# A change to a kernel

A Trainium2 kernel in Tile. Each change is traced through the code before it is run; then its result is given, and at the end why.

## The inputs

From the reference program:

~~~python
D_MODEL = 1024
BATCH = 1
SEQ = 1024
DEPTH = 1
D_MIX = D_MODEL
D_POOL = D_MIX // 2
POOL_WINDOWS = (2, 4, 8, 16)
N_POOL_GROUPS = len(POOL_WINDOWS)
POOL_GROUP = D_POOL // N_POOL_GROUPS
HEAD_DIM = 64
D_ATTN = D_MIX - D_POOL
N_HEADS = D_ATTN // HEAD_DIM
N_KV_HEADS = 2
GQA_GROUP = N_HEADS // N_KV_HEADS
D_KV = N_KV_HEADS * HEAD_DIM
WINDOW = 128
BLOCK = 128
IN_WIDTHS = (D_POOL, D_POOL, D_ATTN, D_KV, D_KV, D_ATTN)
D_IN = sum(IN_WIDTHS)
EPS = 1e-6
NEG_INF = -1e30
CHUNK = 64
Q_BLOCK = 128
H_FOX = 8
H_CHK = 8
W_FOX = H_FOX * HEAD_DIM
W_CHK = H_CHK * HEAD_DIM
LEFT_CHUNKS = 8
MAX_REL = 128
N_REL = 2 * MAX_REL + 1
N_BRANCH = 2
D_FF = 4 * D_MODEL
NEG = -1e30
N_IN = 3 * W_FOX + H_FOX + 3 * W_CHK + N_BRANCH * D_MODEL
SPLITS = tuple(np.cumsum([W_FOX, W_FOX, W_FOX, H_FOX, W_CHK, W_CHK, W_CHK]).tolist())
_drawn_inputs = setup_inputs
def setup_inputs(seed=0):
    out = dict(first_inputs(seed))
    for name, value in second_inputs(seed + 1).items():
        if name != "x":
            out[name + "_2"] = value
    return out
def setup_inputs(seed=0):
    import zlib
    import numpy as np
    out = dict(_drawn_inputs(seed))
    spreads = {}
    factors = {'attn_sinks': 5.432,
     'norm1_2': 8.0,
     'rel_bias_2': 3.264,
     'norm2_2': 3.597,
     'final_norm_2': 2.673}
    for name, (base, spread) in spreads.items():
        noise = np.random.default_rng([zlib.crc32(name.encode()), seed]).standard_normal(out[name].shape)
        drawn = base * np.exp(spread * noise) if base else spread * noise
        out[name] = __import__('jax').numpy.asarray(drawn.astype(out[name].dtype))
    for name, factor in factors.items():
        out[name] = (out[name] * factor).astype(out[name].dtype)
    return out
~~~

## The kernel

This version passes the check below. Parts that the changes do not touch are left out, as marked.

~~~python
import heapq
import math
from collections import deque
from contextlib import ExitStack
import concourse.bass as bass
import concourse.tile as tile
from concourse import mybir
from concourse.masks import make_identity
from concourse._compat import with_exitstack
F32 = mybir.dt.float32
F32R = mybir.dt.float32r
I32 = mybir.dt.int32
# ... lines 13 to 16 left out
D = 1024
# ... lines 18 to 22 left out
class Emit:
    def __init__(self, ctx, tc, a):
        self.tc, self.nc, self.a = tc, tc.nc, a
        pool = lambda n, b, **kw: ctx.enter_context(tc.tile_pool(name=n, bufs=b, **kw))
        self.cp = pool("const", 1)
        self.up = pool("half", NU)
        self.sp = pool("row", 6)
        self.st = pool("stat", 12)
        self.mmp = pool("mm", 2, space=PSUM)
        self.ssp = pool("ss", 1, space=PSUM)
        self.tp = pool("tp", 2, space=PSUM)
        self.op = pool("oo", 2, space=PSUM)
        self.t = 0.0
        self.seq = 0
        self.heap = []
        self.pending = {}
        self.streams = []
        self.dense, self.wide, self.turn = False, False, 0
    def at(self, dt, fn, tag=None):
        self.seq += 1
        heapq.heappush(self.heap, (self.t + dt, self.seq, fn, tag))
        if tag is not None:
            self.pending[tag] = (self.t + dt, self.seq)
    def _pop(self):
        _, q, fn, tag = heapq.heappop(self.heap)
# ... lines 48 to 50 left out
    def need(self, tag):
        while tag in self.pending:
            self._pop()
    def flush(self):
        while self.heap:
            self._pop()
# ... lines 57 to 62 left out
    def u(self, dt=F32, name="u"):
        return self.up.tile([128, 512], dt, name=name, tag="u")
    def row(self, name="r"):
        return self.sp.tile([128, 1040], F32, name=name, tag="r")
    def stat(self, n=4, name="st"):
        return self.st.tile([128, 8], F32, name=name, tag="st")
    def mmt(self):
        self.turn += 1
        if self.wide:
            pool, tag = ((self.mmp, "mm"), (self.op, "O"), (self.tp, "T"))[self.turn % 3]
            return pool.tile([128, 512], F32, name="mm" + tag, tag=tag)
        if self.dense and self.turn % 2:
            return self.op.tile([128, 512], F32, name="mmo", tag="O")
        return self.mmp.tile([128, 512], F32, name="mm", tag="mm")
    def mm(self, out, lhsT, rhs, start, stop, skip=False):
        self.nc.tensor.matmul(out=out, lhsT=lhsT, rhs=rhs, start=start, stop=stop, skip_group_check=skip)
        n = rhs.shape[-1]
        self.pe(max(106.0, n / 2.4 + 3))
# ... lines 81 to 83 left out
    def hi(self, out, in_):
        self.nc.scalar.copy(out, in_)
    def lo(self, out, in0, hi, eng=None):
        (eng or self.nc.vector).tensor_tensor(out=out, in0=in0, in1=hi.bitcast(F32), op=ALU.subtract)
    def rstd(self, ss, n=1):
# ... lines 89 to 93 left out
class Weights:
    def __init__(self, e):
        self.e, self.specs, self.raw, self.parts = e, [], {}, {}
        self.index, self.n_dma, self.n_split = {}, 0, 0
        self.ahead_split, self.ahead_dma = 1, 3
        self.boost = {}
        self.goal, self.next, self.gap = -1, 0.0, 2300.0
        e.streams.append(self)
    def add(self, name, halves):
        self.index[name] = len(self.specs)
        self.specs.append((name, halves))
# ... lines 105 to 107 left out
        tiles = []
        for src, k in self.specs[i][1]:
# ... lines 110 to 112 left out
        self.raw[i] = tiles
# ... lines 114 to 126 left out
    def want(self, i_split, i_dma, goal=-1):
        n = len(self.specs)
        while self.n_dma <= min(max(i_dma, i_split, goal), n - 1):
            self._dma()
        self.goal = max(self.goal, min(goal, n - 1))
        while self.n_split <= min(i_split, n - 1):
            self._split()
    def get(self, name, ahead=None, half=0):
        i = self.index[name]
        a = self.boost.get(half and (name, half) or name, self.ahead_split) if ahead is None else ahead
        self.want(i, i + max(a, self.ahead_dma), i + a)
        return self.parts[name]
    def pop(self, name):
        return self.parts.pop(name)
class Stream:
    def __init__(self, e, gap):
        self.e, self.steps, self.pos, self.goal, self.next, self.gap = e, [], 0, 0, 0.0, gap
        self.mark = {}
        e.streams.append(self)
    def add(self, fn, key=None):
        self.steps.append(fn)
        if key is not None:
            self.mark[key] = len(self.steps)
    def _one(self):
        fn, self.steps[self.pos] = self.steps[self.pos], None
        self.pos += 1
        fn()
    def tick(self):
        if self.pos < min(self.goal, len(self.steps)) and self.e.t >= self.next:
            self._one()
            self.next = self.e.t + self.gap
    def need(self, key, ahead):
        i = self.mark[key]
        while self.pos < i:
            self._one()
        self.goal = max(self.goal, i + ahead)
class Filler:
    def __init__(self, items):
        self.items = deque(items)
        self.left = sum(i[1] for i in items)
        self.done = set()
        self.cur = None
    def step(self):
        while True:
            if self.cur is None:
                if not self.items:
                    return None
                key, _, fn, *ready = self.items[0]
                if ready and not ready[0]():
                    return None
                self.items.popleft()
                self.cur = (key, fn())
            try:
                d = next(self.cur[1])
                self.left -= d
                return d
            except StopIteration:
                self.done.add(self.cur[0])
                self.cur = None
# ... lines 186 to 199 left out
def run(gen):
    for _ in gen:
        pass
class Group:
    def __init__(self, e, kind, h, G, needs=()):
        self.e, self.kind, self.h, self.G, self.needs = e, kind, h, G, needs
        self.qs = list(range(4 * G, 4 * G + 4))
# ... lines 207 to 212 left out
        if kind == "swa":
            banks = [(0, 2), (1, 3)] if G == 0 else [(4, 6), (3, 5, 7)]
        elif G == 0:
            banks = [(0,), (1, 3), (2,)]
        elif kind == "fox":
            banks = [(0,), (1,), (2,), (3,), (4,), (5, 7), (6,)]
        else:
            banks = [(3,), (4,), (2, 0), (5, 7), (1, 6)]
        self.banks = []
        for bank in banks:
# ... lines 223 to 228 left out
        self.tiles = [self.qs[0:2], self.qs[2:4]] if pair else [[i] for i in self.qs]
        self.pair = pair
        self.sb = {}
        self.ready = {}
        self.nb, self.na = len(self.banks), len(self.tiles)
@with_exitstack
def block_kernel(ctx: ExitStack, tc: tile.TileContext, a: dict):
    e = Emit(ctx, tc, a)
    nc = e.nc
    W = Weights(e)
    ctx.enter_context(tc.manual_schedule())
    V, ACT, POOL, SY = nc.vector, nc.scalar, nc.gpsimd, nc.sync
# ... lines 241 to 247 left out
    def rowhalf(w, kt, ch):
        return (w[kt * 128:(kt + 1) * 128, ch * 512:(ch + 1) * 512].unsqueeze(1), 1)
    W.add("k", colunit(w_in, 1536))
    W.add("v", colunit(w_in, 1664))
    W.add("q0", colunit(w_in, 1024))
    for c, n in FILL1:
        if c not in "oh":
            nm, c0 = {"a": ("ag", 1792), "q": ("q", 1024), "u": ("u", 0), "g": ("pg", 512)}[c]
            W.add(nm + n, colunit(w_in, c0 + 128 * int(n)))
    for ch in range(2):
        for j in range(4):
            W.add(f"wo{ch}{j}", [rowhalf(a["w_out"][0], kt, ch) for kt in (2 * j, 2 * j + 1)])
    W.add("va0", colunit(w_in2, 1024, 256))
    W.add("ka0", colunit(w_in2, 512))
    W.add("qa0", colunit(w_in2, 0))
    fill2 = []
    for p in range(8):
# ... lines 265 to 269 left out
        if p == 1:
            fill2.append(("va1", 1024 + 256, "v"))
        if p == 3:
            fill2.insert(len(fill2) - 2, ("vc0", 1544 + 1024, "v"))
        if p == 5:
            fill2.append(("vc1", 1544 + 1024 + 256, "v"))
        for j in range(2):
            fill2.append((f"g{2 * p + j}", 3080 + 128 * (2 * p + j), "g"))
    for name, c, kind in fill2:
        W.add(name, colunit(w_in2, c, 256 if kind == "v" else 128))
# ... lines 280 to 288 stand in the diff
        eng.dma_start(out=r[:, 0:D], in_=x_d[t * 128:(t + 1) * 128, :])
        return r
    gains = cp.tile([128, 3, 8], F32, name="gains")
    def load_gain(i, n):
        SY.dma_start(out=gains[:, i], in_=a[n][0].rearrange("(k p) -> p k", p=128))
    xr = {t: load_x(t, SY) for t in range(2)}
    W.want(-1, 0)
    load_gain(0, "norm_pre")
    xr.update({t: load_x(t, SY) for t in range(2, 4)})
    W.want(-1, 1)
    xr.update({t: load_x(t, SY) for t in range(4, 6)})
    W.want(-1, 2)
# ... lines 301 to 311 left out
    POOL.memset(e.mhalf, -0.5)
    def load_consts():
        load_gain(1, "norm1_2")
        load_gain(2, "norm2_2")
        SY.dma_start(out=sinks, in_=a["attn_sinks"].to_broadcast([128, 8]))
        SY.dma_start(out=dist, in_=a["c_dist"])
        SY.dma_start(out=ratio, in_=a["c_ratio"])
        SY.dma_start(out=pscale, in_=a["pool_scale"][0].rearrange("(k p) -> p k", p=128))
        SY.dma_start(out=fb[:, 0:8], in_=a["forget_bias_2"].to_broadcast([128, 8]))
# ... lines 321 to 324 left out
        POOL.affine_select(out=tri, in_=ones, pattern=[[1, 128]], compare_op=ALU.is_ge, fill=0.0, base=0, channel_multiplier=-1)
        V.tensor_scalar(out=pscale, in0=pscale, scalar1=0.5, scalar2=None, op0=ALU.mult)
        V.tensor_scalar(out=nsinks, in0=sinks, scalar1=-1.0, scalar2=None, op0=ALU.mult)
    def sumsq(src, acc):
        j = e.ssp.tile([128, 1024], F32, name="junk", tag="S")
        n = src.shape[-1]
        ACT.activation(j[:, 0:n], src, AF.Square, accum_out=acc)
# ... lines 332 to 334 left out
            ps = e.tp.tile([128, 512], F32, name="tp", tag="T")
# ... lines 336 to 341 left out
            def f(ps=ps, h=h, l=l, g=g):
                V.scalar_tensor_tensor(out=l, in0=ps, scalar=g, in1=h.bitcast(F32), op0=ALU.mult, op1=ALU.subtract)
# ... lines 344 to 346 left out
        for half in range(2):
            for k in range(KT):
                del hT[key, half, k]
    def g_T(name, half, key, evac, pop=False, ahead=None):
        parts = W.get(name, ahead, half)
        ps = e.mmt()
        for k in range(KT):
            wh, wl = parts[k // 4]
# ... lines 355 to 366 left out
        yield from g_T(name, 1, key, evac, pop=True)
# ... lines 368 to 375 left out
    def split(src, key=None, dt=0.0, store=None, eng=None):
        h, l = e.u(F32R, "sh"), e.u(F32R, "sl")
        e.at(dt, lambda: e.hi(h, src))
        e.at(dt + 600, lambda: e.lo(l, src, h, eng), key)
        return h, l
# ... lines 381 to 391 left out
                def f(q=q, r=r, hi_r=hi_r, lo_r=lo_r, sc=scales[j]):
                    V.scalar_tensor_tensor(out=q[lo_r], in0=ps[r], scalar=sc, in1=q[hi_r].bitcast(F32),
                                           op0=ALU.mult, op1=ALU.subtract)
# ... lines 395 to 419 left out
            def f(kh=kh, kl=kl, r=r, j=j):
                ACT.copy(kh[64:128], ps[r])
                V.tensor_tensor(out=kl[0:64], in0=ps[r], in1=kh[0:64].bitcast(F32), op=ALU.subtract)
# ... lines 423 to 428 left out
    def v_finish1(half):
        ps = e.tp.tile([128, 512], F32, name="tp", tag="T")
# ... lines 431 to 433 left out
        for j in range(2):
            v = e.u(F32R, "v")
            vv = v.rearrange("p (a d) -> p a d", d=128)
            src = ps[:, j * 256:(j + 1) * 256].rearrange("p (a d) -> p a d", d=64)
            ACT.copy(vv[:, :, 0:64], src)
            def f(vv=vv, src=src):
                V.tensor_tensor(out=vv[:, :, 64:128], in0=src, in1=vv[:, :, 0:64].bitcast(F32), op=ALU.subtract)
# ... lines 441 to 445 left out
    def g_V(kind, g, t, last):
        name = f"v{kind[0] if kind == 'chk' else 'a'}{g}"
        parts = W.get(name)
        half, c = t // 4, slice((t % 4) * 128, (t % 4) * 128 + 128)
        ps = e.mmt()
        for k in range(KT):
            wh, wl = parts[k // 2]
# ... lines 453 to 463 left out
        src = ps[:, 0:256].rearrange("p (a d) -> p a d", d=64)
        ACT.copy(vv[:, :, 0:64], src)
        def f():
            V.tensor_tensor(out=vv[:, :, 64:128], in0=src, in1=vv[:, :, 0:64].bitcast(F32), op=ALU.subtract)
# ... lines 468 to 473 left out
    cb, cT = {}, [None]
# ... lines 475 to 483 left out
        POOL.affine_select(out=d[:, w - 128:w], in_=d[:, w - 128:w], pattern=[[-1, 128]], compare_op=ALU.is_ge,
                           fill=NEG, base=0, channel_multiplier=1)
# ... lines 486 to 488 left out
    def att_A(g, n):
        ps = e.ssp.tile([128, 1024], F32, name="S", tag="S")
        todo = [att_S(g, i, ps, 512 * (i % 2) if g.pair else 0) for i in g.tiles[n]]
        t = 100
        for w, f1, f2, f3, i in todo:
# ... lines 494 to 496 left out
            t3 = t + w * 0.83 + 400
# ... lines 498 to 500 left out
    def att_S(g, i, ps, off):
# ... lines 502 to 514 left out
        for half in range(2):
            lo, hi = max(k0, 512 * half), min(k1, 512 * half + 512)
# ... lines 517 to 523 left out
        src = ps[:, k0 + off:k1 + off]
# ... lines 525 to 552 left out
        def f3():
# ... lines 554 to 568 left out
        for kb, qs, o in entries:
# ... lines 570 to 580 left out
        ps = e.tp.tile([128, 512], F32, name="tp", tag="T")
        entries, w = g.banks[n]
        for kb, qs, o in entries:
# ... lines 584 to 597 left out
    def o_done(g):
# ... lines 599 to 602 left out
        dst = OT[kind, p, G]
        tmp = e.u(name="otmp")
        O = g.O
# ... lines 606 to 615 left out
    def steps(groups):
        prev = None
        for g in list(groups) + [None]:
# ... lines 619 to 622 left out
            while ia < na or ib < nb:
                if ib >= nb or (ia < na and ia * nb <= ib * na * 1.25):
                    order.append(("A", ia))
                    ia += 1
                else:
                    order.append(("B", ib))
                    ib += 1
            for w, n in order:
                if w == "A":
                    yield (g.needs if n == 0 else ()), est["S"]
                    att_A(g, n)
                else:
                    t = max([prev.ready[i] for _, qs, _ in prev.banks[n][0] for i in qs] + [est["T"][0]])
                    if n == 2:
                        t = max(t, est["O"][0])
                    yield (), t
                    att_B(prev, n)
            prev = g
        while pts:
            yield (), e.t + 1500
            att_PV()
    def weave(groups, filler, keep):
        n = sum(g.na + g.nb for g in groups) + 2
        for needs, t in steps(groups):
            t0 = e.t
            filler.ensure(needs)
# ... lines 649 to 654 stand in the diff
            sumsq(xt, ss[:, j:j + 1])
        else:
            jn = e.up.tile([128, 1024], mybir.dt.bfloat16, name="junk", tag="u")
            V.scalar_tensor_tensor(out=jn, in0=xt, scalar=1.0, in1=xt, op0=ALU.mult, op1=ALU.mult,
                                   accum_out=ss[:, j:j + 1])
    def prep_scale(r, j, t, eng):
        xt = xr[t][:, 0:D]
        if eng is ACT:
            ACT.activation(xt, xt, AF.Copy, scale=r[:, j:j + 1])
        else:
            V.tensor_scalar(out=xt, in0=xt, scalar1=r[:, j:j + 1], scalar2=None, op0=ALU.mult)
    def transpose_quarter(half, qd, xs, gi, key):
        c = slice(256 * qd, 256 * qd + 256)
        bank = {}
        def some(kk, js):
            if kk not in bank:
                bank[kk] = (e.tp if kk % 2 else e.op).tile([128, 512], F32, name="tq", tag="T" if kk % 2 else "O")
            for k2 in range(2):
                for j in js:
                    k = 2 * kk + k2
                    e.tr(bank[kk][:, 256 * k2 + 128 * j:256 * k2 + 128 * j + 128],
# ... lines 676 to 678 left out
        yield 872.0
        for kk in range(4):
            some(kk, (1,))
            ps = bank[kk]
            for k2 in range(2):
# ... lines 684 to 688 left out
                src = ps[:, 256 * k2:256 * k2 + 256]
                ACT.activation(h[:, c], src, AF.Copy, scale=g)
                def f(h=h, l=l, g=g, src=src):
                    V.scalar_tensor_tensor(out=l[:, c], in0=src, scalar=g, in1=h[:, c].bitcast(F32),
                                           op0=ALU.mult, op1=ALU.subtract)
                e.at(300, f, (key, half, k) if qd else (key, half, k, 0))
            yield 436.0
    def g_Tq(name, half, qd, key, ps):
        parts = W.get(name)
        c2 = slice(256 * qd, 256 * qd + 256)
        for k in range(KT):
            wh, wl = parts[k // 4]
# ... lines 701 to 707 left out
    def interleave(main, side, start, every):
        side, n = side(), 0
        for _ in main:
            t = start()
            if side is not None and t is not None and e.t >= t:
                n += 1
                if n % every == 0:
                    try:
                        next(side)
                    except StopIteration:
                        side = None
        if side is not None:
            run(side)
# ... lines 721 to 738 left out
    for _ in range(2):
        next(kq)
    prep_scale(r2, 0, 2, V)
    for _ in range(3):
# ... lines 743 to 751 left out
    for _ in range(4):
# ... lines 753 to 760 left out
    for _ in range(2):
# ... lines 762 to 775 left out
        SY.dma_start(out=r.rearrange("p (g f) -> p g f", g=4), in_=a["pool_w"][0].rearrange("g p f -> p g f"))
# ... lines 777 to 791 left out
    def pool_sums(g):
        src = ut.pop(g)
# ... lines 794 to 800 left out
        V.tensor_tensor(out=cur[:, 16:32], in0=cur[:, 16:32], in1=ratio[:, 16 * g:16 * g + 16], op=ALU.mult)
        V.scalar_tensor_tensor(out=cur[:, 16:1040], in0=cur[:, 16:1040], scalar=1.0 / w, in1=src[:, 16:1040],
                               op0=ALU.mult, op1=ALU.subtract)
        for half in range(2):
# ... lines 805 to 808 left out
        for half in halves:
# ... lines 810 to 812 left out
            ps = e.tp.tile([128, 512], F32, name="tp", tag="T")
# ... lines 814 to 820 left out
            def f(ps=ps, sg=sg, y=y):
                V.scalar_tensor_tensor(out=y, in0=ps, scalar=pscale[:, g:g + 1], in1=sg, op0=ALU.mult, op1=ALU.mult)
# ... lines 823 to 845 left out
    items = [fill1[c](int(n)) for c, n in FILL1]
# ... lines 847 to 852 left out
    def n_group(ps, lhs, half, t, wparts, kts, ch=None):
        c = slice((t % 4) * 128, (t % 4) * 128 + 128)
        n = len(kts)
        for i, k in enumerate(kts):
            h, l = lhs[k, half]
            wh, wl = wparts[k]
            e.mm(ps, h[:, c], wh, i == 0, False)
            e.mm(ps, h[:, c], wl, False, False)
            e.mm(ps, l[:, c], wh, False, i == n - 1)
            yield 650.0
    gpost = [e.u(name="gp") for _ in range(2)]
    for j in range(2):
        SY.dma_start(out=gpost[j], in_=a["norm_post"][:, 512 * j:512 * j + 512].to_broadcast([128, 512]))
    y0, ssy = {}, {}
    wo_order = [4, 5, 6, 0, 1, 2, 7, 3]
    def out1(ch, ts):
        if ch not in wo:
            wo.clear()
            wp = wo[ch] = {}
            for j in range(4):
                parts = W.get(f"wo{ch}{j}", 3 - j)
                wp[2 * j], wp[2 * j + 1] = parts
                W.pop(f"wo{ch}{j}")
        wp = wo[ch]
        base = W.index[f"wo{ch}3"]
# ... lines 878 to 896 left out
    def out1_evac(ch, t, ps):
# ... lines 898 to 901 left out
        ss = ssy[t]
# ... lines 903 to 907 left out
        xt = x1t.pop(t)
# ... lines 909 to 918 left out
        def f3():
# ... lines 920 to 932 left out
    fl = Filler(items)
# ... lines 934 to 951 left out
    def load_f():
        r = e.u(name="wr")
        SY.dma_start(out=r[:, 0:64].rearrange("p (k f) -> p k f", k=8),
                     in_=w_in2[:, 1536:1544].rearrange("(k p) f -> p k f", p=128))
        ws = [e.u(F32R, "wf") for _ in range(2)]
# ... lines 957 to 969 left out
        ps = e.mmt()
# ... lines 971 to 981 left out
    def decay():
        fps = e.tp.tile([128, 512], F32, name="tp", tag="T")
# ... lines 984 to 1003 left out
        def f3():
# ... lines 1005 to 1009 left out
            cps = e.tp.tile([128, 512], F32, name="tp", tag="T")
# ... lines 1011 to 1028 left out
        cb[h] = [e.u(name="cb") for _ in range(2)]
# ... lines 1030 to 1045 left out
    for _ in range(6):
# ... lines 1047 to 1051 left out
        SY.dma_start(out=r[0:8, 127:383], in_=a["rel_rev"][:, 0:256])
        V.tensor_copy(r[0:8, 0:127], r[0:8, 127:128].to_broadcast([8, 127]))
        SY.dma_start(out=a["e_d"], in_=r[0:8, 0:383])
# ... lines 1055 to 1058 left out
        SY.dma_start(out=b[:, 384:640],
                     in_=a["k_d"][h, 127:127 + 382 * 128].rearrange("(q c) -> q c", c=382)[:, 0:256])
# ... lines 1061 to 1088 left out
    items = []
# ... lines 1090 to 1107 left out
    fl = Filler(items)
# ... lines 1109 to 1122 left out
    weave(groups, fl, 21000.0)
    oT = {}
    orow = {}
    def oa_load(p, G):
        orow[p, G] = e.u(name="oa")
        SY.dma_start(out=orow[p, G], in_=a["o_d"][p, G])
    def o_split():
        for half in range(2):
            for p in range(4):
                e.at(4000 + 2000 * (4 * half + p), lambda half=half, p=p: oT.__setitem__(
                    (p, half), split(orow.pop((p, half)), ("o", p, half))), ("os", p, half))
                oa_load(p, half)
    o_split()
    W.ahead_split = 1
    while fl.step() is not None:
        pass
    e.flush()
    drop_h("h1")
    for half in range(2):
        for p in range(4):
            oT[4 + p, half] = ob.pop((p, half))
    e.dense = True
    gt, mT = {}, {}
    def g_load(j):
        for half in range(2):
# ... lines 1148 to 1159 stand in the diff
                    ps = e.mmt()
                    wh, wl = parts[b]
                    for k in range(4):
                        c = slice(k * 128, k * 128 + 128)
                        e.need(("o", 4 * b + k, half))
                        h, l = oT[4 * b + k, half]
                        e.mm(ps, wh[:, c], h, k == 0, False)
                        e.mm(ps, wh[:, c], l, False, False)
                        e.mm(ps, wl[:, c], h, False, k == 3)
                        yield 650.0
                    g = gt.pop((b, j, half))
                    e.at(50, lambda ps=ps, g=g: V.scalar_tensor_tensor(out=g, in0=g, scalar=1.0, in1=ps,
                                                                       op0=ALU.add, op1=ALU.mult))
# ... lines 1173 to 1219 stand in the diff
                r = e.rstd(ss[:, 2:3])
                xs = e.row("xs")
                for j in range(2):
                    V.tensor_scalar(out=xs[:, 512 * j:512 * j + 512], in0=x2[t, j], scalar1=r, scalar2=None, op0=ALU.mult)
                xs2[t] = xs
                def f4():
# ... lines 1226 to 1285 stand in the diff
            for n, c in (("b1", 2 * q), ("b2", 2 * q + 1)):
                for s in range(2):
                    r = e.u(name="wr")
                    SY.dma_start(out=r.rearrange("p (k f) -> p k f", k=4),
                                 in_=w_up[s * 512:(s + 1) * 512, c * 128:(c + 1) * 128].rearrange("(k p) f -> p k f", p=128))
                    F.raw[q, n, s] = r
        F.source(ld, *((q, n, i) for n in ("b1", "b2") for i in range(2)))
    B11, B21, B12, B22 = ("b1", 0), ("b1", 1), ("b2", 0), ("b2", 1)
    def up_steps(qs):
        sp = lambda q, b, i, last: F.split((q, *b), (q, i), last)
        cm = lambda q, d, x, y: F.comb((q, *d), (q, *x), (q, *y), SUB)
        T3 = ("t3", 0)
        for q in qs:
            sp(q, B11, 1, False)
        for q in qs:
            sp(q, B21, 2, False)
            cm(q, T3, B12, B22), cm(q, B12, B12, B11), cm(q, B11, B22, B12), cm(q, B21, B21, B11)
        for b, i in ((B21, 4), (B12, 5), (B11, 6), (T3, 7), (B22, 3)):
            for q in qs:
                sp(q, b, i, True)
    def up_steps1(q):
        sp = lambda q, b, i, last: F.split((q, *b), (q, i), last)
        cm = lambda d, x, y: F.comb((q, *d), (q, *x), (q, *y), SUB)
        T3 = ("t3", 0)
        if q < 16:
            sp(q, B11, 1, False)
        if q > N0:
            sp(q - 1, B22, 3, True), sp(q - 1, B21, 4, True)
        if q < 16:
            sp(q, B21, 2, False)
            cm(T3, B12, B22), cm(B12, B12, B11), cm(B11, B22, B12)
            sp(q, B11, 6, False), sp(q, B12, 5, True)
            cm(B21, B21, B11)
            F.step(lambda: F.raw.pop((q, *B11)))
            sp(q, T3, 7, True)
    up_steps(range(N0))
    for q in range(N0, 17):
        up_steps1(q)
    n_up = len(F.s.steps)
    ANAME = {1: "11", 2: "12", 3: "s4", 4: "22", 5: "s1", 6: "s2", 7: "s3"}
    def a_load(q, i):
        r = e.u(name="ha")
        SY.dma_start(out=r, in_=hid_d[q, i])
        F.raw[q, "a", i] = r
    def w_load(q, n, j, ch):
# ... lines 1331 to 1363 stand in the diff
        HA[key, k] = (h, l)
        e.at(dt, lambda: e.hi(h, r))
        e.at(dt + 650, lambda: e.lo(l, r, h, eng), ("A", key, k))
    def tr4(half, k, ps=None):
        if ps is None:
            ps = e.tp.tile([128, 512], F32, name="tp", tag="T")
        for j in range(4):
            e.tr(ps[:, j * 128:(j + 1) * 128], xs2[4 * half + j][:, k * 128:(k + 1) * 128], ident)
        return ps
    def prep0():
        for t in range(4):
            e.need(("xs2", t))
        for k in range(KT):
            ps = tr4(0, k)
            key = ("11", k) if k < 4 else ("12", k - 4)
            r = HR[key] = e.u(name="hr")
            h, l = HA[key] = e.u(F32R, "hh"), e.u(F32R, "hl")
            g = gains[:, 2, k:k + 1]
            e.at(50, lambda ps=ps, h=h, g=g: ACT.activation(h, ps, AF.Copy, scale=g))
            e.at(650, lambda ps=ps, r=r, g=g: ACT.activation(r, ps, AF.Copy, scale=g))
            e.at(800, lambda ps=ps, h=h, l=l, g=g: V.scalar_tensor_tensor(
                out=l, in0=ps, scalar=g, in1=h.bitcast(F32), op0=ALU.mult, op1=SUB), ("A", *key))
            yield 436.0
        for t in range(4):
            xs2.pop(t)
    def prep1():
        for t in range(4, 8):
            e.need(("xs2", t))
        for k in range(4):
            if k > 1:
                e.need(("s2", k - 2))
            two = e.ssp.tile([128, 1024], F32, name="S", tag="S") if k % 2 else None
            p21, p22 = (tr4(1, k + 4 * j, None if two is None else two[:, 512 * j:512 * j + 512]) for j in range(2))
            g1, g2 = gains[:, 2, k:k + 1], gains[:, 2, k + 4:k + 5]
            r11, r12 = HR.pop(("11", k)), HR.pop(("12", k))
            x21, s1, s3, s2 = (e.u(name="hr") for _ in range(4))
            h, l = HA["22", k] = e.u(F32R, "hh"), e.u(F32R, "hl")
            stt = lambda out, ps, g, y, op: V.scalar_tensor_tensor(out=out, in0=ps, scalar=g, in1=y, op0=ALU.mult, op1=op)
            e.at(50, lambda p22=p22, h=h, g2=g2: ACT.activation(h, p22, AF.Copy, scale=g2))
            e.at(50, lambda p21=p21, x21=x21, g1=g1: ACT.activation(x21, p21, AF.Copy, scale=g1))
            e.at(800, lambda p21=p21, s3=s3, g1=g1, r11=r11: stt(s3, p21, g1, r11, SUB))
            e.at(1500, lambda p22=p22, s1=s1, g2=g2, x21=x21: stt(s1, p22, g2, x21, ADD))
            e.at(2200, lambda p22=p22, l=l, g2=g2, h=h: stt(l, p22, g2, h.bitcast(F32), SUB), ("A", "22", k))
            e.at(2900, lambda p22=p22, s2=s2, g2=g2, s3=s3: stt(s2, p22, g2, s3, ADD), ("s2", k))
            asplit("s1", k, s1, 2400, POOL)
            asplit("s3", k, s3, 4500, POOL)
            asplit("s2", k, s2, 5500, V)
            e.at(12000 + 1000 * k, lambda r12=r12, s2=s2: V.tensor_tensor(out=r12, in0=r12, in1=s2, op=SUB))
            asplit("s4", k, r12, 14000 + 1000 * k, POOL)
            yield 872.0
        for t in range(4, 8):
            xs2.pop(t)
    def prod(ps, q, i, first=True, ahead=11):
        wh, wl = F.take((q, i), ahead)
        for k in range(4):
            e.need(("A", ANAME[i], k))
# ... lines 1420 to 1429 left out
    def relu2(c, src, q, n, dt=650):
        def f():
            ACT.activation(c, src, AF.Relu)
            ACT.activation(c, c, AF.Square)
            hs[q, n] = c
            if len([1 for x in hs if x[0] == q]) == 4:
                due[0] = max(e.t + 4000, due[0] + 9000)
                e.at(due[0] - e.t, lambda: sums(q))
        e.at(dt, f)
    def sums(q):
        h11, h12, h21, h22 = (hs.pop((q, n)) for n in ("11", "12", "21", "22"))
        s1, s3 = e.u(name="hc"), e.u(name="hc")
        V.tensor_tensor(out=s3, in0=h21, in1=h11, op=SUB)
        V.tensor_tensor(out=s1, in0=h21, in1=h22, op=ADD)
        store(q, 1, h11), store(q, 4, h22), store(q, 5, s1), store(q, 7, s3)
        s2 = h21
        def f():
            V.tensor_tensor(out=s2, in0=h22, in1=s3, op=ADD)
            s4 = e.u(name="hc")
            V.tensor_tensor(out=s4, in0=h12, in1=s2, op=SUB)
            store(q, 2, h12), store(q, 6, s2), store(q, 3, s4)
# ... lines 1451 to 1453 left out
    def vadd(out, ps, sb):
        V.tensor_tensor(out=out, in0=ps, in1=sb, op=ADD)
    def up_first():
        qs = range(N0)
# ... lines 1458 to 1483 left out
            def f(q=q, ps=ps):
                u3 = e.u(name="u3")
                vadd(u3, ps, st[1, q])
                c = st.pop((4, q))
                V.tensor_tensor(out=c, in0=c, in1=u3, op=ADD)
                relu2(c, c, q, "21", 1900)
                V.tensor_tensor(out=u3, in0=st[5, q], in1=u3, op=ADD)
                relu2(u3, u3, q, "22", 3000)
                V.tensor_tensor(out=st[1, q], in0=st[1, q], in1=st.pop((5, q)), op=ADD)
# ... lines 1493 to 1496 left out
            def f(q=q, ps=ps):
                c = st.pop((1, q))
                vadd(c, ps, c)
                relu2(c, c, q, "12")
            e.at(50, f)
    def up_pairs(q0):
# ... lines 1503 to 1506 left out
        def total(q, ps, n, name):
            c = st.pop((n, q))
            vadd(c, ps, c)
            relu2(c, c, q, name, 750)
        for q in range(q0, 17):
            if q == 14:
                F.look = 20
            ahead = 11 if q < 14 else 20
            if q < 16:
                X[q] = e.mmt()
                yield from prod(X[q], q, 1, True, ahead)
                e.at(50, lambda q=q: keep(1, q, X[q]), ("p1", q))
            if q > q0:
                p = q - 1
                e.need(("c22", p))
                yield from prod(Vb[p], p, 3, False, ahead)
                e.at(50, lambda p=p: total(p, Vb.pop(p), 2, "12"))
                e.need(("u3", p))
                yield from prod(X[p], p, 4, False, ahead)
                e.at(50, lambda p=p: relu2(e.u(name="hc"), X.pop(p), p, "21", 0))
            if q < 16:
                Y = e.mmt()
                yield from prod(Y, q, 2, True, ahead)
                e.need(("p1", q))
                e.at(50, lambda q=q, Y=Y: total(q, Y, 1, "11"))
                yield from prod(X[q], q, 6, False, ahead)
                e.at(50, lambda q=q: keep(2, q, X[q]), ("u2", q))
                Vb[q] = e.mmt()
                yield from prod(Vb[q], q, 5, True, ahead)
                e.need(("u2", q))
# ... lines 1537 to 1545 stand in the diff
    run(up_pairs(N0))
    HA.clear()
    acc = {}
    gfin = e.row("gf")
    SY.dma_start(out=gfin[:, 0:D], in_=a["final_norm_2"].unsqueeze(0).to_broadcast([128, D]))
    def x_load(n, t):
# ... lines 1552 to 1583 stand in the diff
            ssf[t] = e.stat(name="ss3")
        xgf[t, ch] = x
        sumsq(x, ssf[t][:, n:n + 1])
    def finish(i, t):
        if i == 2:
            e.at(800, lambda: square(t, 0, acc.pop(("11", t)), 0))
            e.at(2500, lambda: gain(t, 0))
        elif i == 4:
            e.at(800, lambda: square(t + 4, 0, acc.pop(("21", t)), 0))
            e.at(2500, lambda: gain(t + 4, 0))
        elif i == 5:
            e.at(800, lambda: square(t + 4, 1, acc.pop(("22", t)), 1))
            e.at(1700, lambda: root(t + 4))
            e.at(4600, lambda: last(t + 4))
        elif i == 3:
            def f():
                square(t, 1, acc.pop(("12", t)), 1)
                if t == 3:
                    gain(t, 1)
            e.at(800, f)
            e.at(1700, lambda: root(t))
            e.at(4300 if t < 3 else 2000, lambda: last(t, t == 3))
    def gain(row, ch):
        y = e.u(name="xg")
        V.tensor_tensor(out=y, in0=xgf[row, ch], in1=gfin[:, 512 * ch:512 * ch + 512], op=ALU.mult)
        xgf[row, ch] = y
    rsf = {}
    def root(row):
        ss = ssf.pop(row)
        POOL.tensor_tensor(out=ss[:, 2:3], in0=ss[:, 0:1], in1=ss[:, 1:2], op=ADD)
        rsf[row] = e.rstd(ss[:, 2:3])
    def last(row, tail=False):
# ... lines 1616 to 1623 left out
        for ch in (1, 0):
# ... lines 1625 to 1660 left out
~~~

## The check

Each version is built for the chip and then run in the instruction-level simulator with its race detector on. The run must end, and the outputs must be finite and agree with the reference within bounds. A version can fail by a data race, a semaphore race, a deadlock, NaN or inf, wrong values, a read of memory that it has not written, or a refusal by the build. The simulator fills memory that was never written with NaN and refuses most reads of bytes that still belong to an earlier tile. Tile gives a tile its slot at its first write; tiles of one tag take their slots in the order in which the code first writes them, while other ready work may be reordered; a deadlock over slots is found when the kernel is built.

## Change 1, to the kernel above

~~~diff
--- before.py
+++ after.py
@@ -280,9 +280,6 @@
     for j in range(8):
         wa, wb = a["w_branch_a_2"][0], a["w_branch_b_2"][0]
         W.add(f"ab{j}", [(w[:, j * 128:(j + 1) * 128].rearrange("(k p) f -> p k f", p=128), 4) for w in (wa, wb)])
-    for ch in range(2):
-        for j in range(4):
-            W.add(f"wp{ch}{j}", [rowhalf(a["w_out_2"][0], kt, ch) for kt in (2 * j, 2 * j + 1)])
     cp = e.cp
     def load_x(t, eng):
         r = e.row("x")
@@ -649,6 +646,101 @@
             filler.until(e, t)
             filler.pump((filler.left - keep) / max(n, 1) - (e.t - t0))
             n -= 1
+    class Feed:
+        def __init__(self):
+            self.s = Stream(e, 1500.0)
+            self.raw, self.parts = {}, {}
+            self.loads, self.loaded, self.n_lo = [], 0, 0
+            self.req, self.look, self.of, self.late = [], 5, {}, []
+        def source(self, fn, *keys):
+            for k in keys:
+                self.of[k] = len(self.loads) + 1
+            self.loads.append(fn)
+        def step(self, fn, *keys, mark=None):
+            n = max([self.req[-1] if self.req else 0] + [self.of.get(k, 0) for k in keys])
+            self.req.append(n)
+            i = len(self.req) - 1
+            def f():
+                self.load(0, self.req[min(i + self.look, len(self.req) - 1)])
+                n = len(self.late)
+                fn()
+                for _ in range(n):
+                    self.late.pop(0)()
+            self.s.add(f, mark)
+        def load(self, lo, hi):
+            while self.loaded < min(hi, len(self.loads)):
+                self.loads[self.loaded]()
+                self.loaded += 1
+        def ahead(self, n):
+            self.s.goal = max(self.s.goal, n)
+        def split(self, src, dst, last, on_dve=0):
+            def f():
+                r = self.raw.pop(src) if last else self.raw[src]
+                h, l = e.u(F32R, "fh"), e.u(F32R, "fl")
+                e.hi(h, r)
+                self.n_lo += 1
+                eng = V if self.n_lo * on_dve % 14 < on_dve else POOL
+                self.late.append(lambda: e.lo(l, r, h, eng))
+                self.parts[dst] = (h, l)
+            self.step(f, src, mark=dst)
+        def flush(self, n=0):
+            while len(self.late) > n:
+                self.late.pop(0)()
+        def take(self, key, ahead):
+            self.s.need(key, ahead)
+            self.flush()
+            return self.parts.pop(key)
+        def comb(self, dst, x, y, op, eng=V):
+            def f():
+                if dst not in self.raw:
+                    self.raw[dst] = e.u(name="cb")
+                eng.tensor_tensor(out=self.raw[dst], in0=self.raw[x], in1=self.raw[y], op=op)
+            self.step(f, x, y)
+    ADD, SUB = ALU.add, ALU.subtract
+    ORDER = (1, 6, 7, 4, 2, 5, 3)
+    GOES = {1: "11", 6: "12", 7: "22", 4: "21", 2: "11", 5: "22", 3: "12"}
+    def row_steps(F, qs, more=None):
+        if more is not None:
+            for i in ORDER:
+                for q in qs:
+                    fn, *keys = more(q, i)
+                    F.source(fn, *keys)
+        def sp(q, n, i, last=True):
+            F.split((q, "a", i), (q, "a", i), True, 5)
+            F.split((q, "w", n), (q, "w", i), last, 5)
+        def cm(q, d, x, y):
+            F.comb((q, "w", d), (q, "w", x), (q, "w", y), SUB)
+        for q in qs:
+            sp(q, "11", 1, False)
+        for q in qs:
+            cm(q, "t3", "12", "22"), cm(q, "12", "12", "11"), cm(q, "11", "22", "12"), sp(q, "11", 6, False)
+        for q in qs:
+            sp(q, "t3", 7)
+        for q in qs:
+            cm(q, "11", "21", "11"), sp(q, "11", 4)
+        for i, n in ((2, "21"), (5, "12"), (3, "22")):
+            for q in qs:
+                sp(q, n, i)
+    banks = {}
+    def row_prod(F, i, qs, ahead, gather):
+        for q in qs:
+            F.s.need((q, "w", i), ahead)
+        F.flush()
+        ops = [(F.parts.pop((q, "a", i)), F.parts.pop((q, "w", i))) for q in qs]
+        go_on = i in (6, 7, 4, 3)
+        for t in range(4):
+            tc_ = slice(t * 128, t * 128 + 128)
+            if go_on:
+                e.need(("bank", t))
+            else:
+                banks[t] = e.mmt()
+            ps = banks[t]
+            for j, ((h, l), (wh, wl)) in enumerate(ops):
+                e.mm(ps, h[:, tc_], wh, j == 0 and not go_on, False, go_on)
+                e.mm(ps, h[:, tc_], wl, False, False, go_on)
+                e.mm(ps, l[:, tc_], wh, False, j == len(ops) - 1, go_on)
+                yield 650.0
+            e.at(50, lambda t=t, ps=ps: gather(i, t, ps), ("bank", t))
     def prep_sum(ss, j, t, eng):
         xt = xr[t][:, 0:D]
         if eng is ACT:
@@ -1148,12 +1240,34 @@
             for b in range(2):
                 gt[b, j, half] = e.u(name="gl")
                 SY.dma_start(out=gt[b, j, half], in_=a["g_d"][8 * b + j, half])
+    FO = Feed()
+    FO.look = 8
+    def wo2(q, n, j, ch):
+        r = e.u(name="wr")
+        SY.dma_start(out=r, in_=a["w_out_2"][0][(4 * j + q) * 128:(4 * j + q + 1) * 128, ch * 512:ch * 512 + 512])
+        FO.raw[q, "w", n] = r
+    MORE = {1: (("11", 0, 0),), 6: (("12", 0, 1), ("22", 1, 1)), 4: (("21", 1, 0),)}
+    def out_more(q, i):
+        ws = MORE.get(i, ())
+        return (lambda: [wo2(q, *x) for x in ws], *((q, "w", x[0]) for x in ws))
+    row_steps(FO, range(4), out_more)
+    def m_sums(q):
+        m11, m12, m21, m22 = mT.pop((q, 1)), mT.pop((q + 4, 1)), mT.pop((q, 0)), mT.pop((q + 4, 0))
+        s2, s3, s4 = (e.u(name="ms") for _ in range(3))
+        V.tensor_tensor(out=s3, in0=m21, in1=m11, op=SUB)
+        V.tensor_tensor(out=m21, in0=m21, in1=m22, op=ADD)
+        V.tensor_tensor(out=s2, in0=m22, in1=s3, op=ADD)
+        V.tensor_tensor(out=s4, in0=m12, in1=s2, op=SUB)
+        for i, x in {1: m11, 2: m12, 3: s4, 4: m22, 5: m21, 6: s2, 7: s3}.items():
+            FO.raw[q, "a", i] = x
     def merge():
         g_load(0)
         for j in range(8):
             if j < 7:
                 g_load(j + 1)
-            parts = W.get(f"ab{j}", 1 if j < 5 else 4)
+            parts = W.get(f"ab{j}", 1)
+            if j == 5:
+                FO.load(0, 4)
             for half in range(2):
                 ps2 = []
                 for b in range(2):
@@ -1173,47 +1287,43 @@
                     ps2.append(g)
                 ga, gb = ps2
                 e.at(800, lambda ga=ga, gb=gb: V.tensor_tensor(out=ga, in0=ga, in1=gb, op=ALU.add))
-                mT[j, half] = split(ga, ("m", j, half), 1600.0)
+                mT[j, half] = ga
+            if j >= 4:
+                e.at(1800, lambda q=j - 4: m_sums(q), ("ms", j - 4))
             W.pop(f"ab{j}")
     run(merge())
     oT.clear()
     x2, ss2, xs2, xs2_t = {}, {}, {}, {}
     x2_d = nc.dram_tensor("x2_d", (S, D), F32).ap()
     hid_d = nc.dram_tensor("hid_d", (16, 8, 128, 512), F32).ap()
-    def x2_load(ch, t):
+    def out2():
+        for n, i in enumerate(ORDER):
+            if n < 4:
+                for t in range(4):
+                    x2_load(i, t)
+            if n >= 4:
+                F.load(0, n - 3)
+                F.ahead(6 * (n - 4))
+            if i == 1:
+                for q in range(4):
+                    e.need(("ms", q))
+            yield from row_prod(FO, i, range(4), 16, out2_gather)
+    def x2_load(i, t):
+        t, ch = where(i, t)
         x2[t, ch] = e.u(name="x2")
         SY.dma_start(out=x2[t, ch], in_=a["x1_d"][t * 128:(t + 1) * 128, ch * 512:(ch + 1) * 512])
-    def out2(ch):
-        wp = {}
-        for t in range(2):
-            x2_load(ch, t)
-        for j in range(4):
-            parts = W.get(f"wp{ch}{j}", 3 - j)
-            wp[2 * j], wp[2 * j + 1] = parts
-            W.pop(f"wp{ch}{j}")
-        base = W.index[f"wp{ch}3"]
-        for t in range(8):
-            if t + 2 < 8:
-                x2_load(ch, t + 2)
-            W.want(0, base + min(5, (t + 1) // 2 + 1), base + min(4 if ch == 0 else 3, (t + 2) // 2))
-            if ch == 1 and t >= 3:
-                F.load(0, min(N0, t - 2))
-                F.ahead(6 * min(N0, t - 3))
-            for k in range(8):
-                e.need(("m", k, t // 4))
-            ps = e.mmt()
-            yield from n_group(ps, mT, t // 4, t, wp, range(8))
-            out2_evac(ch, t, ps)
-            if t == 3 and ch == 1:
-                for k in range(8):
-                    del mT[k, 0]
-    def out2_evac(ch, t, ps):
+    def where(i, t):
+        return t + 4 * (GOES[i][0] == "1"), int(GOES[i][1]) - 1
+    def out2_gather(i, t, ps):
+        t, ch = where(i, t)
         xt = x2[t, ch]
+        V.scalar_tensor_tensor(out=xt, in0=ps, scalar=0.5, in1=xt, op0=ALU.mult, op1=ALU.add)
+        if i not in (4, 2, 5, 3):
+            return
         if ch == 0:
             ss2[t] = e.stat(name="ss2")
         ss = ss2[t]
-        e.at(50, lambda: V.scalar_tensor_tensor(out=xt, in0=ps, scalar=0.5, in1=xt, op0=ALU.mult, op1=ALU.add))
-        e.at(800, lambda: sumsq(xt, ss[:, ch:ch + 1]))
+        e.at(750, lambda: sumsq(xt, ss[:, ch:ch + 1]))
         if ch == 1:
             def f3():
                 POOL.tensor_tensor(out=ss[:, 2:3], in0=ss[:, 0:1], in1=ss[:, 1:2], op=ALU.add)
@@ -1226,60 +1336,9 @@
                     for j in range(2):
                         SY.dma_start(out=x2_d[t * 128:(t + 1) * 128, 512 * j:512 * j + 512], in_=x2.pop((t, j)))
                 e.at(2500, f4)
-            e.at(1700, f3, ("xs2", t))
-            xs2_t[t] = e.t + 4500
-    class Feed:
-        def __init__(self):
-            self.s = Stream(e, 1500.0)
-            self.raw, self.parts = {}, {}
-            self.loads, self.loaded, self.n_lo = [], 0, 0
-            self.req, self.look, self.of, self.late = [], 5, {}, []
-        def source(self, fn, *keys):
-            for k in keys:
-                self.of[k] = len(self.loads) + 1
-            self.loads.append(fn)
-        def step(self, fn, *keys, mark=None):
-            n = max([self.req[-1] if self.req else 0] + [self.of.get(k, 0) for k in keys])
-            self.req.append(n)
-            i = len(self.req) - 1
-            def f():
-                self.load(0, self.req[min(i + self.look, len(self.req) - 1)])
-                n = len(self.late)
-                fn()
-                for _ in range(n):
-                    self.late.pop(0)()
-            self.s.add(f, mark)
-        def load(self, lo, hi):
-            while self.loaded < min(hi, len(self.loads)):
-                self.loads[self.loaded]()
-                self.loaded += 1
-        def ahead(self, n):
-            self.s.goal = max(self.s.goal, n)
-        def split(self, src, dst, last, on_dve=0):
-            def f():
-                r = self.raw.pop(src) if last else self.raw[src]
-                h, l = e.u(F32R, "fh"), e.u(F32R, "fl")
-                e.hi(h, r)
-                self.n_lo += 1
-                eng = V if self.n_lo * on_dve % 14 < on_dve else POOL
-                self.late.append(lambda: e.lo(l, r, h, eng))
-                self.parts[dst] = (h, l)
-            self.step(f, src, mark=dst)
-        def flush(self, n=0):
-            while len(self.late) > n:
-                self.late.pop(0)()
-        def take(self, key, ahead):
-            self.s.need(key, ahead)
-            self.flush()
-            return self.parts.pop(key)
-        def comb(self, dst, x, y, op, eng=V):
-            def f():
-                if dst not in self.raw:
-                    self.raw[dst] = e.u(name="cb")
-                eng.tensor_tensor(out=self.raw[dst], in0=self.raw[x], in1=self.raw[y], op=op)
-            self.step(f, x, y)
+            e.at(1650, f3, ("xs2", t))
+            xs2_t[t] = e.t + 4450
     F = Feed()
-    ADD, SUB = ALU.add, ALU.subtract
     N0 = 3
     for q in range(16):
         def ld(q=q):
@@ -1331,33 +1390,12 @@
         r = e.u(name="wr")
         SY.dma_start(out=r, in_=w_down[(2 * q + j) * 128:(2 * q + j + 1) * 128, ch * 512:(ch + 1) * 512])
         F.raw[q, "w", n] = r
-    ORDER = (1, 6, 7, 4, 2, 5, 3)
-    def down_steps(c):
-        qs = range(4 * c, 4 * c + 4)
-        src = lambda q, i, *w: F.source(lambda: (a_load(q, i), *(w_load(q, *x) for x in w)), (q, "a", i),
-                                        *((q, "w", x[0]) for x in w))
-        more = {1: (("11", 0, 0),), 6: (("12", 0, 1), ("22", 1, 1)), 4: (("21", 1, 0),)}
-        for i in ORDER:
-            for q in qs:
-                src(q, i, *more.get(i, ()))
-        def sp(q, n, i, last=True):
-            F.split((q, "a", i), (q, "a", i), True, 5)
-            F.split((q, "w", n), (q, "w", i), last, 5)
-        def cm(q, d, x, y):
-            F.comb((q, "w", d), (q, "w", x), (q, "w", y), SUB)
-        for q in qs:
-            sp(q, "11", 1, False)
-        for q in qs:
-            cm(q, "t3", "12", "22"), cm(q, "12", "12", "11"), cm(q, "11", "22", "12"), sp(q, "11", 6, False)
-        for q in qs:
-            sp(q, "t3", 7)
-        for q in qs:
-            cm(q, "11", "21", "11"), sp(q, "11", 4)
-        for i, n in ((2, "21"), (5, "12"), (3, "22")):
-            for q in qs:
-                sp(q, n, i)
+    MORE = {1: (("11", 0, 0),), 6: (("12", 0, 1), ("22", 1, 1)), 4: (("21", 1, 0),)}
+    def down_more(q, i):
+        ws = MORE.get(i, ())
+        return (lambda: (a_load(q, i), *(w_load(q, *x) for x in ws)), (q, "a", i), *((q, "w", x[0]) for x in ws))
     for c in range(4):
-        down_steps(c)
+        row_steps(F, range(4 * c, 4 * c + 4), down_more)
     HA, HR = {}, {}
     def asplit(key, k, r, dt, eng):
         h, l = e.u(F32R, "hh"), e.u(F32R, "hl")
@@ -1537,9 +1575,9 @@
                 yield from prod(X[q], q, 7, False, ahead)
                 e.at(50, lambda q=q: keep(3, q, X[q]), ("u3", q))
                 e.at(750, lambda q=q: total(q, Vb[q], 3, "22"), ("c22", q))
-    run(out2(0))
-    interleave(out2(1), prep0, lambda: xs2_t.get(3), 2)
-    mT.clear()
+    e.wide = True
+    interleave(out2(), prep0, lambda: xs2_t.get(3), 2)
+    e.wide = False
     interleave(up_first(), prep1, lambda: xs2_t[7], 4)
     e.wide = True
     F.look = 11
@@ -1552,32 +1590,14 @@
         row, ch = {"11": (t, 0), "12": (t, 1), "21": (t + 4, 0), "22": (t + 4, 1)}[n]
         g = acc[n, t] = e.u(name="x2")
         SY.dma_start(out=g, in_=x2_d[row * 128:(row + 1) * 128, 512 * ch:512 * ch + 512])
-    banks = {}
-    GOES = {1: "11", 6: "12", 7: "22", 4: "21", 2: "11", 5: "22", 3: "12"}
     def down_prod(c, i):
-        qs = range(4 * c, 4 * c + 4)
         F.s.gap, F.look = (800.0, 20) if c < 3 else (600.0, 24)
-        for q in qs:
-            F.s.need((q, "w", i), 20 if c < 3 else 40)
-        F.flush()
-        ops = [(F.parts.pop((q, "a", i)), F.parts.pop((q, "w", i))) for q in qs]
-        go_on = i in (6, 7, 4, 3)
-        for t in range(4):
-            tc_ = slice(t * 128, t * 128 + 128)
-            if go_on:
-                e.need(("bank", t))
-            else:
-                banks[t] = e.mmt()
-            ps = banks[t]
-            for j, ((h, l), (wh, wl)) in enumerate(ops):
-                e.mm(ps, h[:, tc_], wh, j == 0 and not go_on, False, go_on)
-                e.mm(ps, h[:, tc_], wl, False, False, go_on)
-                e.mm(ps, l[:, tc_], wh, False, j == 3, go_on)
-                yield 650.0
+        def gather(i, t, ps):
             g = acc[GOES[i], t]
-            e.at(50, lambda ps=ps, g=g: vadd(g, ps, g), ("bank", t))
+            vadd(g, ps, g)
             if c == 3:
                 finish(i, t)
+        yield from row_prod(F, i, range(4 * c, 4 * c + 4), 20 if c < 3 else 40, gather)
     ssf, xgf = {}, {}
     def square(t, ch, x, n):
         if t not in ssf:
~~~

### Trace

1. The hunks, in order.
- Weights: the eight `wp{ch}{j}` entries go; tag "u".
- `Feed`, `ADD`, `SUB`, `ORDER`, `GOES` move up. `row_steps` and `row_prod` generalise the down-projection steps; u tiles and four `banks[t]` PSUM tiles.
- `FO` is a Feed over `w_out_2`, with `wo2`, `out_more`, `m_sums`; three new u tiles per q.
- `merge`: `W.get(..., 1)`, `FO.load(0, 4)` at j = 5, raw `mT`, and `m_sums` at 1800.
- `out2` becomes seven products; 16 x2 tiles, `ss2` stats, `xs` rows of tag "r".
- `row_steps` replaces `down_steps`.
- The driver sets `e.wide` and runs one `interleave(out2(), prep0, ..., 2)`.
- `down_prod` uses `row_prod` with a late `gather`.

2. Algebra. `m11` is `mT[q,1]`, so block row 1 is tokens 512 to 1023, and `where` adds 4 to t when GOES starts with "1". That agrees. s3 = A21-A11, s1 = A21+A22, s2 = A22+s3, s4 = A12-s2. Weights: t3 = B12-B22, T1 = B12-B11, T2 = B22-T1, and the fourth is B21-T2. Both factors of product 7 are negated, so it is right. The bank runs P1, P1+P6, +P7, +P4', then P2 fresh, P5 fresh, P5+P3. C11 = P1+P2, C12 = P1+P6+P5+P3, C21 = the four-term chain, C22 = P1+P6+P7+P5. Each gather adds half of the bank onto x2, which is linear. Values close.

3. Keys of `FO`. The (q,"a",i) entries come from `m_sums`, not a source. Could a step run earlier? `tick` needs `pos < goal`; goal stays 0 until `F.s.need`, which comes after `e.need(("ms", q))` for all four q. Loads: i=1 brings "11", i=6 "12" and "22", i=4 "21". "11" is popped at 4, "12" at 5, "t3" at 7, "21" at 2, "22" at 3: each at its last use. Closed by `self.load(0, self.req[...])` before `fn()`.

4. PSUM flags. Product 1 starts with `j == 0 and not go_on`; product 6 continues without start. The Trainium skill's PSUM page says a matmul without first_mm adds where the bits are set, and they stay set after the chain's last matmul. Hardware allows a synchronised read of a partial sum. `e.need(("bank", t))` puts the gather before the next write. Each tile owns a bank, so no other group clears its bits. Closed.

5. PSUM slots. With `wide`, four consecutive `mmt` calls give tag "T" one or two tiles. Do the product 5 tiles hold both T slots while `prep0` wants one? Their turns are T0+9 to T0+12. T falls on t=2, on t=1, or on t=0 and t=3. `prep0` starts only after `xs2_t[3]`, 4450 past the gather of product 5's t=3. By then product 3 has finished t=0, and at most one T tile is still held. One slot is free. This does not block by itself.

6. Stats. `ss2[t]` is made at ch 0 (i=4 and i=2), eight live, as the old ch 0 pass had. `ch == 1` comes at 5 and 3, later. Closed.

7. Rows. `self.sp = pool("row", 6)`, and `f3` takes `xs = e.row("xs")` for each token block. `prep0` reads `xs2[0..3]` in every `tr4(0, k)`, k = 0..7, so none of those four rows is released before the k=7 transposes. Product 5 makes rows 0 to 3; product 3 makes rows 4 to 7. Does the seventh row arrive before k=7 is emitted?
Set e.t = 0 at the start of product 3. One matmul costs 512/2.4+3 = 216, so a yield comes every 649, four per t, 16 in all. The gather of product 5's t=3 runs near 50 to 216, so `xs2_t[3]` is about 4500 to 4670. Yield 7 or 8 is the first counted, and with `every` 2 the first `next(side)` is at yield 8 or 9. Taking 9: k=0 at 5840, k=1 at yield 11 (7560), k=2 at yield 13 (9290), k=3 at yield 15 (11010). The main generator ends at yield 16, about 12080, and k=4 to 7 follow in `run(side)`.

8. The `f3` times. Token block 4: gather after yield 4 (2600), f3 near 4400, fifth row. Block 5: gather after yield 8, f3 near 7000, sixth row. Block 6: gather after yield 12 (8640), f3 near 10400, seventh row. At that point k=3 is not yet emitted, and rows 0 to 3 are all still needed. All six slots are occupied even if no other row is alive.

9. Was it the same before? The old `out2` took 24 matmuls (8 yields) per t. `prep0` began at yield 8 past t=3 and stepped at 8, 10, ... 22, so k=7 was emitted at yield 22. Block 6's matmuls ended at yield 24 and its f3 came 1700 later. Rows 0 to 3 were finished with just before the seventh was wanted. Product 3 spends half the time per block, so that margin is gone.

10. Does the wait close into a cycle? The seventh row's first write is `V.tensor_scalar(out=xs[:, ...])`, queued on VectorE near 10400. It waits for a row slot, hence for the k=7 transposes on TensorE. `prep0` queues on VectorE, 800 after each k, `V.scalar_tensor_tensor(out=l, in0=ps, ...)`, the last reader of that T tile. For k=3 and later these stand behind the blocked write, and the Trainium skill states that VectorE's queue is strict FIFO. Tag "T" has 2 slots, so at the latest k=5 needs a slot whose reader is k=3 or k=4, behind the blocked write. Thus VectorE waits for k=7, k=7 waits for k=5, and k=5 waits for VectorE. Product 3's t=3 gather is also behind it on VectorE.
A one-yield shift in the start changes nothing: five steps done instead of four still leaves k=5 to 7. Only a scheduler that moves the later `prep0` work ahead of the row write would avoid it. The kernel enters `tc.manual_schedule()`, whose body is not printed.

11. Rest. In `down_prod` the gather looks up `acc[GOES[i], t]` when it runs. `finish` pops it at least 800 later, now from within the same callback, so the entry exists. Removing `mT.clear()` is harmless because `m_sums` pops all sixteen. NU is left out and the u total cannot be formed.

12. Weighing. Algebra, keys, PSUM order and late lookups hold. The row tag is the one place where demand exceeds supply: a seventh `xs` is written while rows 0 to 3 still await transposes that stand behind it. The likely outcome is a slot deadlock, found when the kernel is built. The doubt is whether the scheduler may pull the ready VectorE work ahead.

Verdict before the run: it deadlocks (chance of passing: 27 in 100).

### Result

The version deadlocked.

~~~text
DeadlockException: Deadlock detected!
Tile xs_12310 (needed by I-12311, InstTensorScalarPtr from kernel.py::1333) is waiting for a slot of tag 'r' of pool 'row' (bufs=6); all of that tag's slots are held by xs_12095, xs_12131, xs_12165, xs_12200, xs_12227, xs_12263.
Tile tp_12316 (needed by I-12317, InstMatmult from kernel.py::82) is waiting for a slot of tag 'T' of pool 'tp' (bufs=2); all of that tag's slots are held by mmT_12142, tp_12288.
If the tiles on a line above must be live at the same time, raise bufs= for their tag or give some of them another tag.
  line 1677, in kernel: with _tile.TileContext(nc) as tc:
~~~

## Trying a fix

Step 10 found this fault, from step 8's count. `xs_12310` is the seventh row of tag 'r', and six `xs` rows hold all bufs=6. `tp_12316` is the `prep0` tile behind it, with 'T' held by `mmT_12142` and `tp_12288`. The last two row writes must follow `prep0`.

~~~diff
--- before.py
+++ after.py
@@ -1295,4 +1295,5 @@
     oT.clear()
     x2, ss2, xs2, xs2_t = {}, {}, {}, {}
+    held_f3 = {}
     x2_d = nc.dram_tensor("x2_d", (S, D), F32).ap()
     hid_d = nc.dram_tensor("hid_d", (16, 8, 128, 512), F32).ap()
@@ -1337,6 +1338,9 @@
                         SY.dma_start(out=x2_d[t * 128:(t + 1) * 128, 512 * j:512 * j + 512], in_=x2.pop((t, j)))
                 e.at(2500, f4)
-            e.at(1650, f3, ("xs2", t))
-            xs2_t[t] = e.t + 4450
+            if t < 6:
+                e.at(1650, f3, ("xs2", t))
+                xs2_t[t] = e.t + 4450
+            else:
+                held_f3[t] = f3
     F = Feed()
     N0 = 3
@@ -1578,4 +1582,9 @@
     e.wide = True
     interleave(out2(), prep0, lambda: xs2_t.get(3), 2)
+    for t in (2, 3):
+        e.need(("bank", t))
+    for t in (6, 7):
+        e.at(1000, held_f3.pop(t), ("xs2", t))
+    xs2_t[7] = e.t + 3800
     e.wide = False
     interleave(up_first(), prep1, lambda: xs2_t[7], 4)
~~~

Rows 6 and 7 are now written only after every `prep0` transpose, and the 1000 puts them behind the `prep0` reads at 800 and the last `sumsq` at 750. Their slots come from rows 0 to 3, so VectorE waits for work already ahead of it. `prep1` still needs both tags. The risk is tag "u": four `x2` tiles stay live longer beside the 24 tiles of `prep0`, and NU is not printed. A pass is more likely than not. Chance of passing: 68 in 100.

The patched version passed the check.

The run confirms that writing rows 6 and 7 after `prep0` is enough, with tag "u" holding; the patched version was not run on a chip. The patch cures the fault and keeps the seven products. It gives up scaling those rows beside the tail of `prep0`, and `xs2_t[7]` starts `prep1` later. "The last two row writes must follow `prep0`" names one cure at six slots: the message itself offers a larger bufs= or another tag. The printed code shows no second place to mend.

## Why change 1 failed

The rule comes from the slot rule in the check, with each engine kept to its written order as under `tc.manual_schedule()`: a tile that needs a slot is to be written after the last uses of the tile that frees it, or, if ahead of them, so that those uses depend neither on that write nor on anything behind it, such as on its own engine or among the later tiles of its tag. The old pace protected the same six rows. It spent eight yields on a token block where the new last product spends four, so k = 7 was written before block 6 was scaled.

On a chip. The build stops while the instructions are being ordered, so no program exists and nothing reaches a chip.

The trace in hindsight. The verdict of a deadlock was right. Steps 7 to 10 decided it, and they hold.

The message adds to step 5: one `mmT` tile still holds a 'T' slot, likely the bank of t = 3, which left `prep0` one slot. The patched version makes the same `mmt` calls and passes.

The times in steps 7 and 8 are estimates, since the body of `e.tr` is left out, and which k owns the other 'T' tile stays open. Step 10's doubt over `tc.manual_schedule()` rested on an unprinted body; no reordering rescued the build.

To carry over. When a producer loop is made shorter beside an interleaved consumer, recount the live tiles of each tag at the producer's new pace, and check whether the consumer work that frees them is written behind the write that waits.
